# Stage order of the head-norm variance and final-scale steps in the GLA and differential-attention loops, and in the hand-over to cross attention

A Trainium2 kernel in raw Bass, reviewed for correctness before it was run.

## The reference

~~~python
import math
import jax, jax.numpy as jnp
from jax import lax
import numpy as np
D_MODEL = 1024
BATCH = 1
SEQ = 1024
DEPTH = 1
CHUNK = 64
Q_BLOCK = 128
D_MIX = D_MODEL
GLA_WIDTH = D_MIX // 2
GLA_HEADS = 4
GLA_DV = GLA_WIDTH // GLA_HEADS
GLA_DK = GLA_DV // 2
GLA_LOWRANK = 16
GLA_TAU = 16.0
DIFF_WIDTH = D_MIX - GLA_WIDTH
DIFF_HEADS = 4
DIFF_DV = DIFF_WIDTH // DIFF_HEADS
DIFF_DQK = DIFF_DV // 2
ROPE_DIM = DIFF_DQK // 4
ROPE_THETA = 500000.0
MEM_LEN = 256
CROSS_HEADS = 4
CROSS_DH = D_MODEL // CROSS_HEADS
EPS = 1e-6
GLA_QK = GLA_HEADS * GLA_DK
DIFF_QK = DIFF_HEADS * 2 * DIFF_DQK
IN_SPLITS = (GLA_QK, GLA_QK, GLA_WIDTH, GLA_WIDTH, GLA_LOWRANK,
             DIFF_QK, DIFF_QK, DIFF_WIDTH, DIFF_WIDTH)
D_IN = 2 * GLA_QK + 2 * GLA_WIDTH + GLA_LOWRANK + 2 * DIFF_QK + 2 * DIFF_WIDTH
kernel_name = "hybrid_gla_diffattn_parallel_heads"
def rmsnorm(x, w):
    xf = x.astype(jnp.float32)
    y = xf * lax.rsqrt(jnp.mean(xf * xf, axis=-1, keepdims=True) + EPS)
    return (y * w.astype(jnp.float32)).astype(x.dtype)
def head_rmsnorm(o, w):
    o = o.astype(jnp.float32)
    return o * lax.rsqrt(jnp.mean(o * o, axis=-1, keepdims=True) + EPS) * w.astype(jnp.float32)
def split_cols(proj):
    outs, start = [], 0
    for width in IN_SPLITS:
        outs.append(proj[..., start:start + width])
        start += width
    return outs
def rope_tables(positions):
    pos = positions.astype(jnp.float32)
    inv_freq = ROPE_THETA ** (-(jnp.arange(0, ROPE_DIM, 2, dtype=jnp.float32) / ROPE_DIM))
    ang = pos[..., None] * inv_freq
    cos = jnp.concatenate([jnp.cos(ang), jnp.cos(ang)], axis=-1)
    sin = jnp.concatenate([jnp.sin(ang), jnp.sin(ang)], axis=-1)
    return cos, sin
def partial_rope(t, cos, sin):
    t = t.astype(jnp.float32)
    rot, rest = t[..., :ROPE_DIM], t[..., ROPE_DIM:]
    half = ROPE_DIM // 2
    r1, r2 = rot[..., :half], rot[..., half:]
    c = cos[:, :, None, None, :]
    s = sin[:, :, None, None, :]
    rotated = rot * c + jnp.concatenate([-r2, r1], axis=-1) * s
    return jnp.concatenate([rotated, rest], axis=-1)
def gla_chunked(q, k, v, g):
    B, S = q.shape[0], q.shape[1]
    N = S // CHUNK
    def to_chunks(t):
        return t.astype(jnp.float32).reshape(B, N, CHUNK, GLA_HEADS, -1).transpose(0, 3, 1, 2, 4)
    q, k, v, g = to_chunks(q), to_chunks(k), to_chunks(v), to_chunks(g)
    q = q * (GLA_DK ** -0.5)
    G = jnp.cumsum(g, axis=3)
    q_dec = q * jnp.exp(G)
    k_inv = k * jnp.exp(-G)
    causal = jnp.tril(jnp.ones((CHUNK, CHUNK), dtype=bool))
    scores = jnp.einsum('bhncd,bhnsd->bhncs', q_dec, k_inv)
    scores = jnp.where(causal, scores, 0.0)
    o_intra = jnp.einsum('bhncs,bhnse->bhnce', scores, v)
    G_last = G[:, :, :, -1:, :]
    kv_chunk = jnp.einsum('bhncd,bhnce->bhnde', k * jnp.exp(G_last - G), v)
    decay = jnp.exp(G_last[:, :, :, 0, :])
    def step(state, inp):
        dec, kv = inp
        return dec[..., None] * state + kv, state
    init = jnp.zeros((B, GLA_HEADS, GLA_DK, GLA_DV), jnp.float32)
    _, states = lax.scan(step, init, (decay.transpose(2, 0, 1, 3), kv_chunk.transpose(2, 0, 1, 3, 4)))
    states = states.transpose(1, 2, 0, 3, 4)
    o_inter = jnp.einsum('bhncd,bhnde->bhnce', q_dec, states)
    o = o_intra + o_inter
    return o.transpose(0, 2, 3, 1, 4).reshape(B, S, GLA_HEADS, GLA_DV)
def diff_attention(q, k, v, lam):
    B, S = q.shape[0], q.shape[1]
    NB = S // Q_BLOCK
    qh = q.astype(jnp.float32).transpose(0, 2, 3, 1, 4)
    kh = k.astype(jnp.float32).transpose(0, 2, 3, 1, 4)
    vh = v.astype(jnp.float32).transpose(0, 2, 1, 3)
    key_chunk = jnp.arange(S) // CHUNK
    q_blocks = qh.reshape(B, DIFF_HEADS, 2, NB, Q_BLOCK, DIFF_DQK).transpose(3, 0, 1, 2, 4, 5)
    scale = DIFF_DQK ** -0.5
    def one_block(args):
        qb, bi = args
        qpos = bi * Q_BLOCK + jnp.arange(Q_BLOCK)
        allowed = key_chunk[None, :] <= (qpos // CHUNK)[:, None]
        s = jnp.einsum('bhmqd,bhmkd->bhmqk', qb, kh) * scale
        s = jnp.where(allowed, s, -jnp.inf)
        p = jax.nn.softmax(s, axis=-1)
        a = p[:, :, 0] - lam * p[:, :, 1]
        return jnp.einsum('bhqk,bhke->bhqe', a, vh)
    o = lax.map(one_block, (q_blocks, jnp.arange(NB)))
    return o.transpose(1, 0, 3, 2, 4).reshape(B, S, DIFF_HEADS, DIFF_DV)
def cross_attention(h, mem_n, w_q, w_kv, w_o):
    B, S, _ = h.shape
    M = mem_n.shape[1]
    q = (h @ w_q).reshape(B, S, CROSS_HEADS, CROSS_DH)
    kv = mem_n @ w_kv
    k = kv[..., :D_MODEL].reshape(B, M, CROSS_HEADS, CROSS_DH)
    v = kv[..., D_MODEL:].reshape(B, M, CROSS_HEADS, CROSS_DH)
    s = jnp.einsum('bqhd,bkhd->bhqk', q, k).astype(jnp.float32) * (CROSS_DH ** -0.5)
    p = jax.nn.softmax(s, axis=-1).astype(v.dtype)
    o = jnp.einsum('bhqk,bkhd->bqhd', p, v).reshape(B, S, D_MODEL)
    return o @ w_o
def setup_inputs(seed: int = 0) -> dict:
    key = jax.random.key(seed)
    ks = jax.random.split(key, 24)
    f32 = jnp.float32
    nrm = lambda k, shape, scale: jax.random.normal(k, shape, f32) * scale
    x = jax.random.normal(ks[0], (BATCH, SEQ, D_MODEL), f32)
    mem = jax.random.normal(ks[1], (BATCH, MEM_LEN, D_MODEL), f32)
    start = jax.random.randint(ks[2], (BATCH, 1), 0, 1024, dtype=jnp.int32)
    positions = (start + jnp.arange(SEQ, dtype=jnp.int32)[None, :]).astype(jnp.int32)
    return {
        "x": x,
        "mem": mem,
        "positions": positions,
        "norm_mix_w": 1.0 + nrm(ks[3], (DEPTH, D_MODEL), 0.02),
        "w_in": nrm(ks[4], (DEPTH, D_MODEL, D_IN), D_MODEL ** -0.5),
        "w_alpha2": nrm(ks[5], (DEPTH, GLA_LOWRANK, GLA_QK), GLA_LOWRANK ** -0.5),
        "b_alpha2": nrm(ks[6], (DEPTH, GLA_QK), 0.1),
        "gla_norm_w": 1.0 + nrm(ks[7], (DEPTH, GLA_DV), 0.02),
        "lam_q1": nrm(ks[8], (DEPTH, DIFF_DQK), 0.1),
        "lam_k1": nrm(ks[9], (DEPTH, DIFF_DQK), 0.1),
        "lam_q2": nrm(ks[10], (DEPTH, DIFF_DQK), 0.1),
        "lam_k2": nrm(ks[11], (DEPTH, DIFF_DQK), 0.1),
        "diff_norm_w": 1.0 + nrm(ks[12], (DEPTH, DIFF_DV), 0.02),
        "w_out": nrm(ks[13], (DEPTH, D_MIX, D_MODEL), D_MIX ** -0.5),
        "norm_cross_w": 1.0 + nrm(ks[14], (DEPTH, D_MODEL), 0.02),
        "norm_mem_w": 1.0 + nrm(ks[15], (DEPTH, D_MODEL), 0.02),
        "w_cq": nrm(ks[16], (DEPTH, D_MODEL, D_MODEL), D_MODEL ** -0.5),
        "w_ckv": nrm(ks[17], (DEPTH, D_MODEL, 2 * D_MODEL), D_MODEL ** -0.5),
        "w_co": nrm(ks[18], (DEPTH, D_MODEL, D_MODEL), D_MODEL ** -0.5),
        "final_norm_w": 1.0 + nrm(ks[19], (D_MODEL,), 0.02),
    }
def reference(x, mem, positions, norm_mix_w, w_in, w_alpha2, b_alpha2, gla_norm_w,
              lam_q1, lam_k1, lam_q2, lam_k2, diff_norm_w, w_out,
              norm_cross_w, norm_mem_w, w_cq, w_ckv, w_co, final_norm_w):
    B, S, _ = x.shape
    f32 = jnp.float32
    cos, sin = rope_tables(positions)
    for l in range(DEPTH):
        h = rmsnorm(x, norm_mix_w[l])
        proj = h @ w_in[l]
        gq, gk, gv, ggate, ga, dq, dk, dv, dgate = split_cols(proj)
        g_logit = (ga @ w_alpha2[l] + b_alpha2[l]).astype(f32)
        g = jax.nn.log_sigmoid(g_logit) / GLA_TAU
        o_gla = gla_chunked(gq.reshape(B, S, GLA_HEADS, GLA_DK),
                            gk.reshape(B, S, GLA_HEADS, GLA_DK),
                            gv.reshape(B, S, GLA_HEADS, GLA_DV),
                            g.reshape(B, S, GLA_HEADS, GLA_DK))
        o_gla = head_rmsnorm(o_gla, gla_norm_w[l]) * jax.nn.silu(
            ggate.astype(f32).reshape(B, S, GLA_HEADS, GLA_DV))
        lam_init = 0.8 - 0.6 * math.exp(-0.3 * l)
        lam = (jnp.exp(jnp.sum(lam_q1[l].astype(f32) * lam_k1[l].astype(f32)))
               - jnp.exp(jnp.sum(lam_q2[l].astype(f32) * lam_k2[l].astype(f32))) + lam_init)
        q = partial_rope(dq.reshape(B, S, DIFF_HEADS, 2, DIFF_DQK), cos, sin)
        k = partial_rope(dk.reshape(B, S, DIFF_HEADS, 2, DIFF_DQK), cos, sin)
        o_diff = diff_attention(q, k, dv.reshape(B, S, DIFF_HEADS, DIFF_DV), lam)
        o_diff = head_rmsnorm(o_diff, diff_norm_w[l]) * (1.0 - lam_init) * jax.nn.silu(
            dgate.astype(f32).reshape(B, S, DIFF_HEADS, DIFF_DV))
        mixed = jnp.concatenate([o_gla.reshape(B, S, GLA_WIDTH),
                                 o_diff.reshape(B, S, DIFF_WIDTH)], axis=-1).astype(x.dtype)
        x = x + mixed @ w_out[l]
        hc = rmsnorm(x, norm_cross_w[l])
        mem_n = rmsnorm(mem, norm_mem_w[l])
        x = x + cross_attention(hc, mem_n, w_cq[l], w_ckv[l], w_co[l])
    return rmsnorm(x, final_norm_w)
_drawn_inputs = setup_inputs
def setup_inputs(seed=0):
    import zlib
    import numpy as np
    out = dict(_drawn_inputs(seed))
    spreads = {}
    factors = {'norm_mix_w': 3.011,
     'b_alpha2': 3.294,
     'gla_norm_w': 7.163,
     'lam_k1': 8.0,
     'lam_q2': 8.0,
     'diff_norm_w': 8.0,
     'norm_cross_w': 8.0,
     'norm_mem_w': 8.0,
     'final_norm_w': 2.838}
    for name, (base, spread) in spreads.items():
        noise = np.random.default_rng([zlib.crc32(name.encode()), seed]).standard_normal(out[name].shape)
        drawn = base * np.exp(spread * noise) if base else spread * noise
        out[name] = __import__('jax').numpy.asarray(drawn.astype(out[name].dtype))
    for name, factor in factors.items():
        out[name] = (out[name] * factor).astype(out[name].dtype)
    return out
~~~

## The kernel before

This version passed the check below.

Parts that the change does not touch are left out, as marked.

~~~python
import math
from contextlib import ExitStack
import numpy as np
from concourse import mybir
F32 = mybir.dt.float32
F32R = mybir.dt.float32r
BF16 = mybir.dt.bfloat16
I32 = mybir.dt.int32
U32 = mybir.dt.uint32
ALU = mybir.AluOpType
ACT = mybir.ActivationFunctionType
AX = mybir.AxisListType
P = 128
S, D, M = 1024, 1024, 256
TT, KT, MT = S // P, D // P, M // P
EPS = 1e-6
CH = 64
GH, GDK, GDV, RANK = 4, 64, 128, 16
DH_N, DQK, DV = 4, 64, 128
XH, XD = 4, 256
ROPE, THETA = 16, 500000.0
LAM_INIT = 0.8 - 0.6 * math.exp(0.0)
NPAIR = GH // 2
NCH = S // CH
GLA_STEPS, DIFF_STEPS = NPAIR * TT, DH_N * TT
NEG = -1e30
C_GQ, C_GK, C_GV, C_GG, C_GA, C_DQ = 0, 256, 512, 1024, 1536, 1552
WC = 512
NW = 13
NRAW = 4
NSTAGE = 4
NV = 11
GROUPS = [("gqk",)] + [("gla", p) for p in range(NPAIR)] + [("diff", h) for h in range(DH_N)]
GROUPS += [("ck", 0), ("ck", 1), ("cv", 0), ("cv", 1), ("out", 0), ("out", 1)]
for _half in range(2):
    GROUPS += [("cq", 0), ("cq", 1), ("co", 0), ("co", 1)]
def group_stages():
    use = [[("G0", n, c) for n in range(2) for c in range(4)]]
    use += [[("proj", p * TT + t) for t in range(TT)] for p in range(NPAIR)]
    use += [[("proj", GLA_STEPS + h * TT + t) for t in range(TT)] for h in range(DH_N)]
    use += [[("K", 4 * g + c) for c in range(4)] for g in range(2)]
    use += [[("V", g, m) for m in range(MT)] for g in range(2)]
    use += [[("X", g, t) for t in range(TT)] for g in range(2)]
    for half in range(2):
        use += [[("Q", half, 2 * g + c // 2, c % 2) for c in range(4)] for g in range(2)]
        use += [[("C", half, g, t) for t in range(TT // 2)] for g in range(2)]
    return use
def stages():
    plan = [("zeros",)]
    def load(tiles):
        for n in range(len(tiles) + 2):
            if n < len(tiles):
                plan.append(("sq", tiles[n]))
            if 1 <= n <= len(tiles):
                plan.append(("scale", tiles[n - 1]))
            if n >= 2:
                plan.extend(("tr", tiles[n - 2], kk) for kk in range(2))
                if tiles[n - 2] == 2:
                    plan.append(("const",))
    load([0, 1, 2, 3])
    plan.extend([("ga", 0), ("sq", 4), ("G0", 0, 0), ("z", 0), ("scale", 4), ("sq", 5), ("tr", 4, 0), ("tr", 4, 1)])
    plan.extend([("scale", 5), ("sq", 6), ("scale", 6), ("sq", 7), ("scale", 7), ("gate", 0)])
    plan.extend([("G0", 0, 1), ("G0", 0, 2), ("G0", 0, 3)])
    plan.extend(("tr", t, kk) for t in (5, 6, 7) for kk in range(2))
    plan.extend([("G0e", 0, c) for c in range(4)])
    plan.extend([("ga", 1), ("sq", TT), ("sq", TT + 1), ("G0", 1, 0), ("scale", TT), ("scale", TT + 1), ("rope",), ("z", 1)])
    plan.extend([("gate", 1), ("G0", 1, 1), ("G0", 1, 2)])
    plan.extend(("tr", t, kk) for t in (TT, TT + 1) for kk in range(2))
    plan.extend([("G0", 1, 3)] + [("G0e", 1, c) for c in range(4)])
    plan.append(("glaprep",))
    plan.extend([("proj", 0), ("qk", 0), ("kdT", 0)])
    for s in range(GLA_STEPS):
        plan.extend([("sc", s), ("kv", s)])
        if s + 1 < GLA_STEPS:
            plan.extend([("qk", s + 1), ("kdT", s + 1)])
        if s:
            plan.extend([("ovar", s - 1), ("ofin", s - 1)])
        plan.extend([("proj", s + 1), ("o", s)])
    plan.extend([("proj", GLA_STEPS + 1), ("ovar", GLA_STEPS - 1), ("ofin", GLA_STEPS - 1), ("TQK", 0)])
    for i in range(DIFF_STEPS):
        plan.append(("S", i))
        if i >= 2:
            plan.extend([("pvvar", i - 2), ("pvfin", i - 2)])
        if i + 1 < DIFF_STEPS:
            plan.append(("TQK", i + 1))
        plan.append(("comb", i))
        if i + 2 < DIFF_STEPS:
            plan.append(("proj", GLA_STEPS + i + 2))
        if i == DIFF_STEPS - 1:
            plan.append(("K", 0))
        if i:
            plan.append(("PV", i - 1))
        plan.extend(("T", i, g) for g in range(i % TT // 4 + 1))
    last = DIFF_STEPS - 1
    plan.extend([("pvvar", last - 1), ("pvfin", last - 1), ("K", 1), ("K", 2), ("PV", last), ("pvvar", last)])
    plan.extend([("pvfin", last), ("Ke", 0)])
    plan.extend([("loadm", 0), ("loadm", 1), ("K", 3), ("Ke", 1), ("Ke", 2), ("Ke", 3)])
    fill = [[("K", c), ("Ke", c)] for c in range(4, 8)] + [[("V", g, m)] for g in range(2) for m in range(MT)]
    for t in range(TT):
        plan.extend(fill[t])
        plan.extend(("MT", t, kk) for kk in range(2))
        if t + 2 < TT:
            plan.append(("loadm", t + 2))
    plan.extend(("loadx", t) for t in range(TT))
    plan.append(("loadw",))
    for t in range(TT):
        plan.append(("X", 0, t))
    for t in range(TT):
        plan.extend([("X", 1, t), ("nsq", t)])
        if 1 <= t <= 4:
            plan.extend(("HT", t - 1, kk) for kk in range(2))
    for half in range(2):
        plan.extend([("Q", half, 0, 0), ("Q", half, 0, 1), ("SC", half, 0), ("Q", half, 1, 0),
                     ("soft", half, 0), ("Q", half, 1, 1)])
        turned = [("HT", t, kk) for t in range(4, TT) for kk in range(2)] if half == 0 else []
        for h in range(1, XH):
            plan.extend([("SC", half, h), ("PT", half, h - 1, 0), ("PT", half, h - 1, 1)])
            if h + 1 < XH:
                plan.extend([("Q", half, h + 1, 0), ("soft", half, h)])
                plan.extend([("O", half, h - 1, 0), ("Q", half, h + 1, 1), ("O", half, h - 1, 1)])
            else:
                plan.extend(turned[:2])
                plan.extend([("soft", half, h), ("O", half, h - 1, 0)])
                plan.extend(turned[2:4])
                plan.append(("O", half, h - 1, 1))
                plan.extend(turned[4:])
        plan.extend([("PT", half, XH - 1, 0), ("PT", half, XH - 1, 1), ("O", half, XH - 1, 0), ("O", half, XH - 1, 1)])
        for t in range(4):
            plan.append(("C", half, 0, t))
        for t in range(4):
            plan.append(("C", half, 1, t))
            plan.append(("fin", 4 * half + t))
    return plan
def with_weights(plan):
    use = group_stages()
    place = {stage: n for n, stage in enumerate(plan)}
    def behind(stage):
        n = place[stage]
        if stage[0] == "proj":
            ends = ("o",) if stage[1] <= GLA_STEPS else ("T",)
            while n + 1 < len(plan) and not (plan[n][0] in ends and plan[n + 1][0] not in ends):
                n += 1
        elif stage[0] == "Q" and stage[2] % 2 == stage[3] == 1:
            while plan[n][0] != "PT":
                n += 1
            n += 1
        return plan[n]
    after = {}
    for g in range(1, len(use)):
        before = use[g - 1]
        early = NW - KT
        for k in range(KT):
            where = before[(k + 1) * len(before) // (early + 1)] if k < early and len(before) > 4 else (
                before[min(k // 2, len(before) - 2)] if k < early else before[-1])
            after.setdefault(behind(where), []).append(("w", g * KT + k))
    for k in range(KT):
        after.setdefault(("tr", k // 2, 1), []).append(("w", k))
    out = []
    for stage in plan:
        out.append(stage)
        out.extend(sorted(after.get(stage, [])))
    order = [stage[1] for stage in out if stage[0] == "w"]
    assert order == sorted(order)
    return out
PLAN = with_weights(stages())
SEEN = {}
NTH = {}
for _stage in PLAN:
    SEEN[_stage[0]] = SEEN.get(_stage[0], 0) + 1
    NTH[_stage] = SEEN[_stage[0]]
def at(kind, *which):
    return NTH[(kind, *which)]
def rings(kinds):
    out = {}
    for stage in PLAN:
        if stage[0] in kinds:
            out[stage] = len(out)
    return out
TR = rings({"TQK", "T", "MT", "HT", "PT"})
PJ = rings({"K", "V", "X", "Q", "O", "C"})
PJ_BANKS = (0, 2, 3, 1)
GROUP_OF = {stage: g for g, use in enumerate(group_stages()) for stage in use}
FIRST_USE = {use[0] for use in group_stages()}
LAST_USE = {use[-1] for use in group_stages()}
SPLIT = rings({"Ke", "V", "Q", "O"})
def new_states(s):
    n = 2 * (s % TT) + 1
    return [n, n + 1] if n + 1 < NCH else [n]
def state_no(s, n):
    return s // TT * (NCH - 1) + n
def wait(eng, sem, value):
    if value > 0:
        eng.wait_ge(sem, value)
def build(nc, a, out):
    with ExitStack() as ctx:
        def sb(name, shape, dt=F32, stack=ctx):
            return stack.enter_context(nc.sbuf_tensor(name, shape, dt))
        def sem(name):
            return ctx.enter_context(nc.semaphore(name))
        bank0 = ctx.enter_context(nc.psum_tensor("bank0", [P, 512], F32))
        bank1 = ctx.enter_context(nc.psum_tensor("bank1", [P, 512], F32))
        wide = ctx.enter_context(nc.psum_tensor("banks2to5", [P, 4, 512], F32))
        last2 = ctx.enter_context(nc.psum_tensor("banks6to7", [P, 2, 512], F32))
        banks = [bank0[:, :], bank1[:, :]] + [wide[:, j, :] for j in range(4)] + [last2[:, j, :] for j in range(2)]
        actT_hi = sb("actT_hi", [P, KT, S], F32R)
        actT_lo = sb("actT_lo", [P, KT, S], F32R)
        w_hi = sb("w_hi", [P, NW, WC], F32R)
        w_lo = sb("w_lo", [P, NW, WC], F32R)
        w_raw = sb("w_raw", [P, NRAW, WC])
        ident = sb("ident", [P, P])
        gla_mask = sb("gla_mask", [P, P])
        row_pick = sb("row_pick", [P, P], BF16)
        row_neg = sb("row_neg", [P, CH], BF16)
        nw_mix = sb("nw_mix", [P, KT])
        nw_cross = sb("nw_cross", [P, KT])
        nw_mem = sb("nw_mem", [P, KT])
        nw_head = sb("nw_head", [P, 2])
        scale_out = sb("scale_out", [P, 2])
        rope_c = sb("rope_c", [P, TT, ROPE])
        rope_s = sb("rope_s", [P, TT, ROPE])
        neg_lam = sb("neg_lam", [P, 1])
        neg_half = sb("neg_half", [P, 4])
        junk = sb("junk", [P, D], BF16)
        sq_in = sb("sq_in", [P, TT + MT])
        var_in = sb("var_in", [P, TT + MT])
        rs_in = sb("rs_in", [P, TT + MT])
        sq_x = sb("sq_x", [P, 2 * TT])
        var_x = sb("var_x", [P, 2 * TT])
        rs_x = sb("rs_x", [P, 2 * TT])
        sq_o = sb("sq_o", [P, 2, 2])
        var_o = sb("var_o", [P, 2, 2])
        rs_o = sb("rs_o", [P, 2, 2])
        decay = sb("decay", [P, NPAIR, NCH])
        b_gate = sb("b_gate", [P, NPAIR])
        rot_c = sb("rot_c", [P, 4, ROPE])
        rot_s = sb("rot_s", [P, 4, ROPE])
        neg_max = sb("neg_max", [P, 2, 2])
        neg_maxs = sb("neg_maxs", [P, 2, 2])
        exp_sum = sb("exp_sum", [P, 2, 2])
        inv_sum = sb("inv_sum", [P, 1])
        map_ratio = sb("map_ratio", [P, 1])
        eps_sum = sb("eps_sum", [P, 2])
        x_negmax = sb("x_negmax", [P, 4])
        x_negmaxs = sb("x_negmaxs", [P, 4])
        x_sum = sb("x_sum", [P, 4])
        x_inv = sb("x_inv", [P, 4])
        part1 = ExitStack()
        memT_hi = sb("memT_hi", [P, KT, M], F32R, part1)
        memT_lo = sb("memT_lo", [P, KT, M], F32R, part1)
        gate = sb("gate", [P, 512], F32, part1)
        mix_out = sb("mix_out", [P, 512], F32, part1)
        tanh_g = sb("tanh_g", [P, 256], F32, part1)
        o_f = sb("o_f", [P, 2, 2, P], F32, part1)
        pv_f = sb("pv_f", [P, 2, P], F32, part1)
        zone_z = ExitStack()
        q_dec = sb("q_dec", [P, NPAIR, S], F32, zone_z)
        k_inv = sb("k_inv", [P, NPAIR, S], F32, zone_z)
        k_end = sb("k_end", [P, NPAIR, S], F32, zone_z)
        zone_z.close()
        qkT_hi = sb("qkT_hi", [P, 2, S], F32R, part1)
        qkT_lo = sb("qkT_lo", [P, 2, S], F32R, part1)
        prob = sb("prob", [P, 2, S], F32, part1)
        zone_a = ExitStack()
        stage_in = sb("stage_in", [P, NSTAGE, D], F32, zone_a)
        g_u = sb("g_u", [P, NPAIR, 512], F32, zone_a)
        g_l = sb("g_l", [P, NPAIR, 512], F32, zone_a)
        g_keep = sb("g_keep", [P, 512], F32, zone_a)
        ga_raw = sb("ga_raw", [P, KT, RANK], F32, zone_a)
        ga_both = sb("ga_both", [P, KT, P], F32R, zone_a)
        gaT = sb("gaT", [2 * RANK, 512], F32, zone_a)
        wa2 = sb("wa2", [2 * RANK, GH * GDK], F32, zone_a)
        lam_in = sb("lam_in", [P, 4, DQK], F32, zone_a)
        lam_pr = sb("lam_pr", [P, 2, DQK], F32, zone_a)
        lam_s = sb("lam_s", [P, 4], F32, zone_a)
        pos_i = sb("pos_i", [P, TT], I32, zone_a)
        pos_f = sb("pos_f", [P, TT], F32, zone_a)
        ang = sb("ang", [P, TT, ROPE // 2], F32, zone_a)
        ang_k = sb("ang_k", [P, TT, ROPE // 2], I32, zone_a)
        ang_f = sb("ang_f", [P, TT, ROPE // 2], F32, zone_a)
        ang2 = sb("ang2", [P, 2, TT, ROPE // 2], F32, zone_a)
        ang_w = sb("ang_w", [P, 2, TT, ROPE // 2], F32, zone_a)
        sin2 = sb("sin2", [P, 2, TT, ROPE // 2], F32, zone_a)
        zone_a.close()
        dv2 = sb("dv2", [P, NV, 2, P], F32R, part1)
        qk_tok = sb("qk_tok", [P, 2, 4, DQK], F32, part1)
        zone_b = ExitStack()
        q_hi = sb("q_hi", [P, 2, 4, CH], F32R, zone_b)
        q_lo = sb("q_lo", [P, 2, 4, CH], F32R, zone_b)
        k_hi = sb("k_hi", [P, 2, P], F32R, zone_b)
        k_lo = sb("k_lo", [P, 2, P], F32R, zone_b)
        ke_hi = sb("ke_hi", [P, 2, P], F32R, zone_b)
        ke_lo = sb("ke_lo", [P, 2, P], F32R, zone_b)
        v2 = sb("v2", [P, 2, 2, 256], F32R, zone_b)
        sc_f = sb("sc_f", [P, 2, P], F32, zone_b)
        sc_hi = sb("sc_hi", [P, 2, P], F32R, zone_b)
        sc_lo = sb("sc_lo", [P, 2, P], F32R, zone_b)
# ... lines 297 to 313 left out
        mixed = nc.dram_tensor("mixed", (S, D), F32, kind="Internal").ap()
# ... lines 315 to 381 left out
        def ring_job(stage):
            kind, *w = stage
            ps = banks[6 + TR[stage] % 2]
            if kind == "TQK":
                c = cols(w[0] % TT)
                return qkT_hi[:, :, c], qkT_lo[:, :, c], ps[:, 0:256].rearrange("p (j c) -> p j c", j=2)
# ... lines 388 to 412 left out
        def _(sp):
# ... lines 414 to 446 left out
            for stage in PLAN:
# ... lines 448 to 451 left out
                elif kind == "w":
                    if w[0] + NRAW < len(GROUPS) * KT:
                        sp.wait_ge(w_dve, w[0] + 1)
                        load_weight(w[0] + NRAW)
                elif kind == "ofin":
                    s = w[0]
                    p, t = divmod(s, TT)
                    sp.wait_ge(of_dve, at("ofin", s))
                    sp.dma_start(mixed[cols(t), 256 * p:256 * p + 256],
                                 mix_out[:, 256 * (s % 2):256 * (s % 2) + 256]).then_inc(d_mixg[s % 2], 16)
                elif kind == "pvfin":
                    i = w[0]
                    h, t = divmod(i, TT)
                    sp.wait_ge(pf_dve, at("pvfin", i))
                    sp.dma_start(mixed[cols(t), GH * GDV + P * h:GH * GDV + P * h + P],
                                 mix_out[:, P * (i % 4):P * (i % 4) + P]).then_inc(d_mixd[i % 4], 16)
                elif kind == "loadm":
                    t = w[0]
                    if t == 0:
                        for j in range(2):
                            sp.wait_ge(d_mixg[j], 16 * GLA_STEPS // 2)
                        for j in range(4):
                            sp.wait_ge(d_mixd[j], 16 * DIFF_STEPS // 4)
# ... lines 475 to 490 left out
        def _(pool):
# ... lines 492 to 504 left out
            for stage in PLAN:
# ... lines 506 to 509 left out
                elif kind == "o":
                    j = w[0] % 2
                    rsqrt(rs_o[:, j, :], var_o[:, j, :], 2, o_dve, at("o", w[0]), o_pool)
                elif kind == "PV":
                    j = w[0] % 2
                    rsqrt(rs_o[:, j, 0:1], var_o[:, j, 0:1], 1, pv_dve, at("PV", w[0]), pv_pool)
                elif kind == "nsq":
                    c = slice(w[0], w[0] + 1)
# ... lines 518 to 522 left out
        def _(act):
# ... lines 524 to 529 left out
            def square(src, total, sem_done, value):
# ... lines 531 to 533 left out
                act.activation(junk[:, 0:n], src, ACT.Square, accum_out=total).then_inc(sem_done, 1)
                squared.append((sem_done, value))
            def copy(dst, src, scale=1.0):
                return act.activation(dst, src, ACT.Copy, scale=scale)
            for stage in PLAN:
# ... lines 539 to 599 left out
                elif kind == "kdT":
# ... lines 601 to 604 left out
                    copy(ke_hi[:, s % 2, :], bank1[:, 0:P]).then_inc(kd_act, 1)
                elif kind == "proj" and w[0] < GLA_STEPS:
                    s = w[0]
                    act.wait_ge(pj_pe, s + 1)
# ... lines 609 to 627 left out
                elif kind == "o":
                    s = w[0]
                    act.wait_ge(o_sum, s + 1)
                    for hh in range(2):
                        square(o_f[:, s % 2, hh, :], sq_o[:, s % 2, hh:hh + 1], o_act, 2 * s + hh + 1)
                elif kind == "proj":
                    s = w[0]
                    i = s - GLA_STEPS
                    act.wait_ge(pj_pe, s + 1)
                    if i >= 2:
                        act.wait_ge(ring_pe, TR[("TQK", i - 2)] + 1)
                    copy(qk_tok[:, i % 2, :, ROPE:DQK],
                         bank0[:, 0:256].rearrange("p (j c) -> p j c", j=4)[:, :, ROPE:DQK])
# ... lines 641 to 643 left out
                    act.activation(tanh_g[:, 0:P], bank0[:, 384:512], ACT.Tanh, scale=0.5).then_inc(pj_act, 1)
                elif kind in ("TQK", "T", "MT", "HT", "PT"):
                    act.wait_ge(ring_pe, TR[stage] + 1)
                    if stage == ("TQK", 0):
                        act.wait_ge(qk_dve, GLA_STEPS)
                        act.wait_ge(kd_pe, GLA_STEPS)
                    elif kind == "TQK":
                        act.wait_ge(s_pe, w[0])
                    elif stage == ("T", 0, 0):
                        act.wait_ge(of_dve, GLA_STEPS)
                    elif kind == "T":
                        act.wait_ge(pv_pe, w[0])
                    elif kind == "MT":
                        act.wait_ge(pj_pe, GLA_STEPS + DIFF_STEPS)
                    elif kind == "HT":
                        act.wait_ge(pr_pe, PJ[("X", 1, w[0])] + 1 if w[0] < 4 else PJ[("Q", 0, 3, 1)] + 1)
# ... lines 660 to 664 left out
                elif kind == "S":
# ... lines 666 to 675 left out
                    last.then_inc(s_act, 1)
                elif kind == "PV":
                    i = w[0]
                    act.wait_ge(pv_sum, i + 1)
                    square(pv_f[:, i % 2, :], sq_o[:, i % 2, 0:1], pv_act, i + 1)
                elif kind in ("Ke", "V", "Q", "O"):
                    job = ("K", w[0]) if kind == "Ke" else stage
                    act.wait_ge(pr_pe, PJ[job] + 1)
                    if stage == ("Ke", 0):
                        act.wait_ge(pf_dve, DIFF_STEPS)
                    if stage == ("O", 0, 0, 0):
# ... lines 687 to 718 left out
        def _(dve):
# ... lines 720 to 728 left out
            for stage in PLAN:
# ... lines 730 to 800 left out
                elif kind == "gate":
# ... lines 802 to 810 left out
                    G = g_l[:, :, :].rearrange("p a (j c) -> p (a j) c", c=CH)
# ... lines 812 to 848 left out
                elif kind == "kdT":
                    s = w[0]
                    dve.wait_ge(kd_act, s + 1)
                    lo_part(ke_lo[:, s % 2, :], bank1[:, 0:P], ke_hi[:, s % 2, :]).then_inc(kd_dve, 1)
                elif kind == "proj" and w[0] < GLA_STEPS:
                    s = w[0]
                    dve.wait_ge(pj_act, s + 1)
# ... lines 856 to 885 left out
                elif kind == "o":
# ... lines 887 to 889 left out
                    dve.tensor_reduce(o_f[:, s % 2, :, :], halves, AX.X, ALU.add).then_inc(o_sum, 1)
                elif kind == "ovar":
                    s = w[0]
                    dve.wait_ge(o_act, 2 * s + 2)
                    dve.tensor_scalar(var_o[:, s % 2, :], sq_o[:, s % 2, :], 1.0 / GDV, EPS,
                                      ALU.mult, ALU.add).then_inc(o_dve, 1)
                elif kind == "ofin":
                    s = w[0]
                    j = s % 2
# ... lines 899 to 905 left out
                    last.then_inc(of_dve, 1)
                elif kind == "proj":
                    s = w[0]
                    i = s - GLA_STEPS
                    t = i % TT
                    if i == 0:
                        dve.wait_ge(dve_c, 4)
                    dve.wait_ge(pj_act, s + 1)
                    lo_part(dv2[:, i % NV, 1, :], bank0[:, 256:384], dv2[:, i % NV, 0, :])
                    dve.wait_ge(of_dve, GLA_STEPS - (i < 2))
                    wait(dve, pf_dve, i - 3)
                    dve.scalar_tensor_tensor(gate[:, P * (i % 4):P * (i % 4) + P], tanh_g[:, 0:P], 1.0,
# ... lines 918 to 922 left out
                    if i >= 2:
                        dve.wait_ge(ring_pe, TR[("TQK", i - 2)] + 1)
                    dve.tensor_tensor(rot_s[:, :, 0:h], ps[:, :, h:ROPE], sn[:, :, 0:h], ALU.mult)
                    dve.tensor_tensor(rot_s[:, :, h:ROPE], ps[:, :, 0:h], sn[:, :, h:ROPE], ALU.mult)
                    then_wait(dve.tensor_tensor(rot_c[:, :, :], ps[:, :, 0:ROPE], cs, ALU.mult))
                    dve.tensor_tensor(rot, rot_c[:, :, :], rot_s[:, :, :], ALU.add).then_inc(pj_dve, 1)
                elif kind in ("TQK", "T", "MT", "HT", "PT"):
                    hi, lo, ps = ring_job(stage)
                    dve.wait_ge(ring_act, TR[stage] + 1)
# ... lines 932 to 940 left out
                elif kind == "comb":
# ... lines 942 to 950 left out
                    dve.scalar_tensor_tensor(prob[:, 0, 0:n], prob[:, 1, 0:n], map_ratio[:, :],
                                             prob[:, 0, 0:n], ALU.mult, ALU.add).then_inc(s_dve, 1)
                elif kind == "PV":
                    i = w[0]
                    dve.wait_ge(pv_pe, i + 1)
                    halves = bank1[:, 0:2 * P].rearrange("p (a c) -> p c a", a=2)
                    dve.tensor_reduce(pv_f[:, i % 2, :], halves, AX.X, ALU.add).then_inc(pv_sum, 1)
                elif kind == "pvvar":
                    i = w[0]
                    j = i % 2
                    dve.wait_ge(pv_act, i + 1)
                    dve.scalar_tensor_tensor(var_o[:, j, 0:1], sq_o[:, j, 0:1], 1.0 / DV, eps_sum[:, j:j + 1],
                                             ALU.mult, ALU.add).then_inc(pv_dve, 1)
                elif kind == "pvfin":
                    i = w[0]
                    dve.wait_ge(pv_pool, i + 1)
                    if i < 4:
                        dve.wait_ge(d_mixg[i // 2], 16 * GLA_STEPS // 2)
                    else:
                        dve.wait_ge(d_mixd[i % 4], 16 * (i // 4))
                    c = slice(P * (i % 4), P * (i % 4) + P)
                    dve.scalar_tensor_tensor(mix_out[:, c], pv_f[:, i % 2, :], rs_o[:, i % 2, 0:1], gate[:, c],
                                             ALU.mult, ALU.mult).then_inc(pf_dve, 1)
                elif kind in ("Ke", "V", "Q", "O"):
                    job = ("K", w[0]) if kind == "Ke" else stage
                    hi, lo, ps, scale = late_job(job)
                    dve.wait_ge(pr_act, SPLIT[stage] + 1)
# ... lines 978 to 1014 left out
        def _(pe):
# ... lines 1016 to 1053 left out
            for stage in PLAN:
# ... lines 1055 to 1088 left out
                elif kind == "kdT":
# ... lines 1090 to 1094 left out
                    pe.transpose(bank1[:, 0:P], k_end[:, p, cols(t)], ident[:, :]).then_inc(kd_pe, 1)
                elif kind == "proj":
                    s = w[0]
                    wait(pe, pj_dve, s)
# ... lines 1099 to 1132 left out
                elif kind == "o":
# ... lines 1134 to 1160 left out
                    last.then_inc(o_pe, 1)
                elif kind == "TQK":
                    i = w[0]
                    pe.wait_ge(pj_dve, GLA_STEPS + i + 1)
                    if i == 0:
                        pe.wait_ge(o_sum, GLA_STEPS)
                    tok = qk_tok[:, i % 2, :, :].rearrange("p (j m) c -> p j (m c)", j=2)
                    turn(stage, [tok[:, 0, :], tok[:, 1, :]])
                elif kind == "S":
                    i = w[0]
                    t = i % TT
                    n = P * (t + 1)
                    pe.wait_ge(ring_dve, TR[("TQK", i)] + 1)
                    wait(pe, s_act, i)
                    if i == 0:
                        pe.wait_ge(dve_c, 1)
                        pe.wait_ge(st_dve, state_no(GLA_STEPS - 1, NCH - 1))
                    for g in range(0, n, 512):
                        keys = slice(g, min(g + 512, n))
# ... lines 1180 to 1193 left out
                elif kind == "T":
                    i, g = w
                    pe.wait_ge(s_dve, i + 1)
                    turn(stage, [prob[:, 0, cols(b)] for b in range(4 * g, min(4 * g + 4, i % TT + 1))])
                elif kind == "PV":
                    i = w[0]
                    t = i % TT
                    pe.wait_ge(ring_dve, TR[("T", i, t // 4)] + 1)
                    wait(pe, pv_sum, i)
                    if i == 0:
                        pe.wait_ge(kd_dve, GLA_STEPS)
                    for b in range(t + 1):
                        v = (i - t + b) % NV
# ... lines 1207 to 1210 left out
                elif kind == "K":
                    ps = late_bank(stage)
                    if w[0] == 0:
                        pe.wait_ge(pj_dve, GLA_STEPS + DIFF_STEPS)
                    if w[0] == 1:
                        pe.wait_ge(s_act, DIFF_STEPS)
# ... lines 1217 to 1278 left out
NAMES = ["x", "mem", "positions", "norm_mix_w", "w_in", "w_alpha2", "b_alpha2", "gla_norm_w", "lam_q1", "lam_k1",
         "lam_q2", "lam_k2", "diff_norm_w", "w_out", "norm_cross_w", "norm_mem_w", "w_cq", "w_ckv", "w_co",
         "final_norm_w"]
def kernel(**inputs):
# ... lines 1283 to 1286 left out
    for name in NAMES:
        array = np.ascontiguousarray(inputs[name])
        arrays[f"in_{name}"] = array
        args[name] = nc.dram_tensor(f"in_{name}", array.shape, mybir.dt.from_np(array.dtype),
                                    kind="ExternalInput").ap()
    out = nc.dram_tensor("out", (1, S, D), F32, kind="ExternalOutput").ap()
# ... lines 1293 to 1296 left out
~~~

## The change

The kernel drives every engine from one static stage list. The change issues the small variance steps (`ovar`, `pvvar`) earlier, ahead of the next score stage, so that the Pool engine's rsqrt runs while the Vector engine does other work. The matching final steps (`ofin`, `pvfin`) mostly keep their places. At the end of differential attention, other stages are placed between each variance step and its final step, so that the Vector engine need not stand waiting for the rsqrt.

~~~diff
--- before.py
+++ after.py
@@ -69,19 +69,23 @@
     plan.extend([("G0", 1, 3)] + [("G0e", 1, c) for c in range(4)])
     plan.append(("glaprep",))
     plan.extend([("proj", 0), ("qk", 0), ("kdT", 0)])
     for s in range(GLA_STEPS):
+        if s:
+            plan.append(("ovar", s - 1))
         plan.extend([("sc", s), ("kv", s)])
         if s + 1 < GLA_STEPS:
             plan.extend([("qk", s + 1), ("kdT", s + 1)])
         if s:
-            plan.extend([("ovar", s - 1), ("ofin", s - 1)])
+            plan.append(("ofin", s - 1))
         plan.extend([("proj", s + 1), ("o", s)])
-    plan.extend([("proj", GLA_STEPS + 1), ("ovar", GLA_STEPS - 1), ("ofin", GLA_STEPS - 1), ("TQK", 0)])
+    plan.extend([("ovar", GLA_STEPS - 1), ("proj", GLA_STEPS + 1), ("ofin", GLA_STEPS - 1), ("TQK", 0)])
     for i in range(DIFF_STEPS):
+        if i >= 2:
+            plan.append(("pvvar", i - 2))
         plan.append(("S", i))
         if i >= 2:
-            plan.extend([("pvvar", i - 2), ("pvfin", i - 2)])
+            plan.append(("pvfin", i - 2))
         if i + 1 < DIFF_STEPS:
             plan.append(("TQK", i + 1))
         plan.append(("comb", i))
         if i + 2 < DIFF_STEPS:
@@ -91,10 +95,10 @@
         if i:
             plan.append(("PV", i - 1))
         plan.extend(("T", i, g) for g in range(i % TT // 4 + 1))
     last = DIFF_STEPS - 1
-    plan.extend([("pvvar", last - 1), ("pvfin", last - 1), ("K", 1), ("K", 2), ("PV", last), ("pvvar", last)])
-    plan.extend([("pvfin", last), ("Ke", 0)])
+    plan.extend([("pvvar", last - 1), ("K", 1), ("pvfin", last - 1), ("K", 2), ("PV", last), ("pvvar", last)])
+    plan.extend([("Ke", 0), ("pvfin", last)])
     plan.extend([("loadm", 0), ("loadm", 1), ("K", 3), ("Ke", 1), ("Ke", 2), ("Ke", 3)])
     fill = [[("K", c), ("Ke", c)] for c in range(4, 8)] + [[("V", g, m)] for g in range(2) for m in range(MT)]
     for t in range(TT):
         plan.extend(fill[t])
~~~

## The check

The check is the build for the chip, then a run in the instruction-level simulator with its race detector on. The run must end, and the outputs must be finite and agree with the reference within bounds. The ways it can end:

A. it passes
B. a data race: two accesses to the same memory (SBUF, PSUM or DRAM) that nothing orders, a PSUM bank conflict among them
C. a semaphore race: a wait that different increments can meet, or an increment or clear that is not ordered with a wait and can change what the wait sees
D. deadlock or hang: instructions wait on each other for ever, whether the build finds the cycle, the simulator stops, or the run times out
E. NaN or inf turns up in an output or on the way
F. wrong values: finite, but they differ from the reference by more than the check allows
G. a read of memory that was never written or still holds another tile's data, or an access out of bounds
H. the build refuses the kernel: no space, an operand or instruction that the hardware rules do not allow, or a check of the builder such as low-precision accumulation
I. the chip stops the program with an error

## The review, before the run

All engines walk the same `PLAN` in order, so moving a stage changes the program order of every engine that handles it. Each semaphore wait was written for the old order and has to be checked against the new one.

**GLA loop, `ovar(s-1)` before `sc(s)`.** The Vector engine waits `o_act >= 2*(s-1)+2`. ACT supplies that in `o(s-1)`, which needs only `o_sum` from the Vector engine's own earlier `o(s-1)`. No cycle.
- `var_o` and `rs_o` alternate by parity. `ofin(s-3)`, which waited for the Pool engine, precedes `ovar(s-1)`. Safe.
- `sq_o` slot `s%2` is rewritten by ACT only after `o_sum` reaches `s+1`, and that follows `ovar(s-2)`. Safe.

**GLA to diff hand-over.** `proj(17)` (i=1) waits `of_dve >= GLA_STEPS - 1 = 15`. `ofin(14)` has been issued by then. It writes gate columns 128:256, while `ofin(15)` uses 256:512. Safe, and the order of these two is unchanged.

**Diff loop, `pvvar(i-2)` before `S(i)`.** The wait is `pv_act >= i-1`, and ACT gives it in `PV(i-2)` during trip i-1.
- `eps_sum` slot parity: `comb(i)`, the next writer of that parity, still comes later.
- The Pool engine's `rs_o` write follows `pv_dve`, which follows `pvfin(i-4)` in Vector order. Safe.

**Counts.** `at()`, `TR`, `PJ` and `SPLIT` are derived from `PLAN`, and the relative order within each kind is unchanged. Weight stages stay sorted: the stages they are anchored to keep their relative order. The extra `K(1)` ahead of `pvfin(last-1)` adds no visible dependence of PE on that final step.

**The tail deserves the least trust.** The old order was `pvvar(last)`, `pvfin(last)`, `Ke(0)`. The new one is `("Ke", 0), ("pvfin", last)`. Three unchanged lines meet here:

- ACT in `Ke(0)`: `if stage == ("Ke", 0): act.wait_ge(pf_dve, DIFF_STEPS)`. `DIFF_STEPS` is 4*8 = 32.
- Vector in `Ke(0)`: `dve.wait_ge(pr_act, SPLIT[stage] + 1)`. `Ke(0)` is the first stage in the `SPLIT` ring, so this is `pr_act >= 1`.
- Vector in `pvfin`: `...).then_inc(pf_dve, 1)`, one increment per step. SP's `wait_ge(pf_dve, at("pvfin", i))` confirms that count.

When the Vector engine reaches `Ke(0)`, `pvfin(0)` to `pvfin(30)` have run, so `pf_dve` is 31. It waits for the first `pr_act`, which ACT posts when its `Ke(0)` copy is done. ACT will not start that copy until `pf_dve` is 32. The 32nd increment is `pvfin(31)`, which now sits behind `Ke(0)` in the Vector engine's in-order stream. ACT waits for Vector and Vector waits for ACT.

No other increment breaks the cycle. The only visible `pf_dve` increment is in `pvfin`. The `SPLIT` indexing implies that nothing raises `pr_act` before `Ke(0)`; the other `SPLIT` kinds, `V`, `Q` and `O`, all come later in the plan. SP then stops at `pvfin(last)`, also needing 32, so `loadm` never runs and nothing downstream can help.

The guard presumably protects buffers still live until the last `pvfin`. Swapping the two stages would need that guard removed or relaxed with its hazard handled another way, and the diff edits only `stages()`. Everything before this point appears ordered, so no race should be reported earlier. Shapes, dtypes, arithmetic and allocation are untouched.

Chances: A 2%, B 2%, C 1%, D 93%, E 0.5%, F 0.5%, G 0.5%, H 0.5%, I 0%.

Forecast: D

## The result

The version deadlocked.

~~~text
DeadlockException: Deadlock detected!
simulate(): machine quiescent with 19 timeline(s) still parked — deadlock:
  core 0 I-2106: parked on SemWait { wait: SyncWait { sync_type: semaphore, id: 189, ant_name: Some("pv_done"), wait_mode: sem_ge_imm, wait_value: Some(32), wait_reg: None }, receive_overhead_ns: 8 }
  core 0 I-2108: parked on DeviceAcquire { device: Engine { engine: Activation, component: WAIT_STAGE }, role: OTHER, parts: DeviceParts { mask: 65535, mode: 0 } }
  core 0 I-319: parked on SemWait { wait: SyncWait { sync_type: semaphore, id: 189, ant_name: Some("pv_done"), wait_mode: sem_ge_imm, wait_value: Some(32), wait_reg: None }, receive_overhead_ns: 0 }
  core 0 I-4630: parked on SemWait { wait: SyncWait { sync_type: semaphore, id: 191, ant_name: Some("late_proj_hi"), wait_mode: sem_ge_imm, wait_value: Some(1), wait_reg: None }, receive_overhead_ns: 7 }
  core 0 I-4632: parked on DeviceAcquire { device: Engine { engine: DVE, component: WAIT_STAGE }, role: OTHER, parts: DeviceParts { mask: 65535, mode: 0 } }
  core 0 I-687: parked on SemWait { wait: SyncWait { sync_type: semaphore, id: 194, ant_name: Some("res_var"), wait_mode: sem_ge_imm, wait_value: Some(1), wait_reg: None }, receive_overhead_ns: 35 }
  core 0 I-689: parked on DeviceAcquire { device: Engine { engine: Pool, component: WAIT_STAGE }, role: OTHER, parts: DeviceParts { mask: 65535, mode: 0 } }
  core 0 I-691: parked on DeviceAcquire { device: Engine { engine: Pool, component: WAIT_STAGE }, role: OTHER, parts: DeviceParts { mask: 65535, mode: 0 } }
  core 0 I-693: parked on DeviceAcquire { device: Engine { engine: Pool, component: WAIT_STAGE }, role: OTHER, parts: DeviceParts { mask: 65535, mode: 0 } }
  core 0 I-695: parked on DeviceAcquire { device: Engine { engine: Pool, component: WAIT_STAGE }, role: OTHER, parts: DeviceParts { mask: 65535, mode: 0 } }
  core 0 I-697: parked on DeviceAcquire { device: Engine { engine: Pool, component: WAIT_STAGE }, role: OTHER, parts: DeviceParts { mask: 65535, mode: 0 } }
  core 0 I-699: parked on DeviceAcquire { device: Engine { engine: Pool, component: WAIT_STAGE }, role: OTHER, parts: DeviceParts { mask: 65535, mode: 0 } }
  core 0 I-701: parked on DeviceAcquire { device: Engine { engine: Pool, component: WAIT_STAGE }, role: OTHER, parts: DeviceParts { mask: 65535, mode: 0 } }
  core 0 I-703: parked on DeviceAcquire { device: Engine { engine: Pool, component: WAIT_STAGE }, role: OTHER, parts: DeviceParts { mask: 65535, mode: 0 } }
  core 0 I-711: parked on DeviceAcqui
~~~

## The repair

A later version passed the same check. Against the failing version:

~~~diff
--- before.py
+++ after.py
@@ -91,19 +91,19 @@
         if i + 2 < DIFF_STEPS:
             plan.append(("proj", GLA_STEPS + i + 2))
         if i == DIFF_STEPS - 1:
             plan.append(("K", 0))
         if i:
             plan.append(("PV", i - 1))
         plan.extend(("T", i, g) for g in range(i % TT // 4 + 1))
     last = DIFF_STEPS - 1
     plan.extend([("pvvar", last - 1), ("K", 1), ("pvfin", last - 1), ("K", 2), ("PV", last), ("pvvar", last)])
-    plan.extend([("Ke", 0), ("pvfin", last)])
+    plan.extend([("pvfin", last), ("Ke", 0)])
     plan.extend([("loadm", 0), ("loadm", 1), ("K", 3), ("Ke", 1), ("Ke", 2), ("Ke", 3)])
     fill = [[("K", c), ("Ke", c)] for c in range(4, 8)] + [[("V", g, m)] for g in range(2) for m in range(MT)]
     for t in range(TT):
         plan.extend(fill[t])
         plan.extend(("MT", t, kk) for kk in range(2))
         if t + 2 < TT:
             plan.append(("loadm", t + 2))
     plan.extend(("loadx", t) for t in range(TT))
     plan.append(("loadw",))
~~~

## Why

**The fault.** The tail of `stages()` was reordered to `plan.extend([("Ke", 0), ("pvfin", last)])`. Before, it was `plan.extend([("pvfin", last), ("Ke", 0)])`. Every engine walks the one `PLAN`, so this line changes the Vector engine's program order. The waits inside those stages did not change.

**Code order at the stop.** `last` is `DIFF_STEPS - 1`, that is 31.

- Vector engine: `pvvar(31)`, then `Ke(0)` with `dve.wait_ge(pr_act, SPLIT[stage] + 1)`, then `pvfin(31)` with `.then_inc(pf_dve, 1)`. `Ke(0)` is the first stage in the `SPLIT` ring, so its wait is for 1.
- ScalarE: `PV(31)` with its square, then `Ke(0)`. There `act.wait_ge(pr_pe, PJ[job] + 1)` comes first, then `act.wait_ge(pf_dve, DIFF_STEPS)`, and after that, in lines left out, the work that raises `pr_act`; the message below agrees with that order.

`pvfin(0)` to `pvfin(30)` add one each, so `pf_dve` stands at 31. ScalarE waits for 32. The 32nd increment lies behind the Vector engine's `Ke(0)` wait. That wait needs the first `pr_act`, which lies behind ScalarE's wait for 32. Each holder sits after its own wait, so neither engine can move.

**The tool's message.** It shows a wait on `pv_done` for 32, twice, and one on `late_proj_hi` for 1. The lines that create the semaphores are left out. The values 32 and 1, and the neighbouring entries parked for Activation and DVE, match `pf_dve` and `pr_act`. The second wait for 32 fits SP in `pvfin(31)`, `sp.wait_ge(pf_dve, at("pvfin", i))`. The Pool entries behind `res_var` are downstream: by its printed branches, Pool's next work in `PLAN` after `PV(31)` is `nsq`, far past the stall.

**The repair.** It restores `("pvfin", last), ("Ke", 0)`, and that is all it changes. The Vector engine then posts the 32nd increment before it asks for `pr_act`. ScalarE's wait is met, the copy runs, and `pr_act` follows. This cures the fault: the guard on `pf_dve` stays in place and the cycle is gone.

**What is not involved.** The earlier `ovar(s - 1)` ahead of `sc`, the `ovar` before `proj` at the hand-over, the earlier `pvvar(i - 2)` ahead of `S(i)`, and `("K", 1)` placed before `("pvfin", last - 1)` all remain in the version that passed. So none of them breaks this check.

**Not settled.** The printed lines do not show which buffer the `pf_dve` guard in `Ke(0)` protects, so whether it could be relaxed instead is open (not run). The message is cut off, so where TensorE and the remaining timelines were parked is not shown.

## On a chip

The kernel would hang on a chip too, because the cycle is made of the kernel's own semaphore waits and the Vector and Scalar engines' in-order instruction streams. The Trainium skill's "Debugging Trainium Hangs" lists an unsatisfiable set of semaphore waits as a kernel-level cause of hangs. No chip run is shown.

## The review in hindsight

The forecast was D, and the message bears it out with the same two values, 32 and 1. The deciding step was to place the Vector engine's `Ke(0)` wait and `pvfin(31)` increment in their new order, then set `if stage == ("Ke", 0): act.wait_ge(pf_dve, DIFF_STEPS)` against 31 increments issued. The review also looked for any other increment that could break the cycle.

Two smaller points did not affect the outcome. In the hand-over paragraph, "It writes gate columns 128:256" follows a sentence about `ofin(14)` and can be misread. By the printed line it is `proj(17)`, with i equal to 1, that writes those columns of `gate`; the wait on `of_dve` orders that write after `ofin(14)`. And "`comb(i)`, the next writer of that parity" states as fact a write to `eps_sum` that no printed line shows; it should have been marked as an inference.

## What to carry to other kernels

When stages move in a stage list that every engine walks, list for each swapped pair which semaphores each stage waits on and which it raises, on every engine that handles it. If one engine's part of stage A waits for the count that stage B raises, and the raising engine's own part of A waits, directly or through other engines, for something the first engine raises after that wait, B must come before A in the raising engine's stream. Pay most attention to waits special-cased for one stage at a phase boundary, such as a wait for a whole phase's total, since the last increment of that phase must not slip behind a wait that depends on the guarded stage.
